# Hybrid attention block with modulated norms and a routed 32-expert MLP

A Trainium2 kernel in Tile, and a series of changes to it. Each change is traced through the code, then its result is given.

The kernel normalizes and modulates 512 rows and 256 context rows, projects them, runs two attention branches and then a routed MLP with up to 128 gathered rows per expert, with a guarded path for larger counts. Most matrix products split fp32 operands into a float32r high part and a remainder; before the MLP, weights pass through the `wraw`, `wh` and `wl` slots of the pool `wp`. TensorE accumulates in PSUM, ScalarE and VectorE evacuate and post-process, GpSimd takes side arithmetic and indirect DMAs, and most weights arrive on the SP queue. Deferred TensorE work sits in the list `late` until `flush` emits it. Tile derives every semaphore from tile accesses; a tile takes its slot at its first write and frees it after its last access.

## The inputs

The reference program's inputs, by name, type and shape:

~~~text
x: float32 [1, 512, 1024]
c: float32 [1, 1024]
ctx: float32 [1, 256, 1024]
c_ctx: float32 [1024]
w_ada: float32 [1, 1024, 6144]
b_ada: float32 [1, 6144]
norm_attn: float32 [1, 1024]
w_in: float32 [1, 1024, 4352]
q_norm_a: float32 [1, 64]
k_norm_a: float32 [1, 64]
q_norm_b: float32 [1, 64]
k_norm_b: float32 [1, 64]
lambda_q1: float32 [1, 64]
lambda_k1: float32 [1, 64]
lambda_q2: float32 [1, 64]
lambda_k2: float32 [1, 64]
subln_b: float32 [1, 128]
w_oa: float32 [1, 512, 1024]
w_ob: float32 [1, 512, 1024]
w_out: float32 [1, 1024, 1024]
norm_mlp: float32 [1, 1024]
router_w: float32 [1, 1024, 32]
router_b: float32 [1, 32]
w_gate: float32 [1, 32, 1024, 1024]
b_gate: float32 [1, 32, 1024]
w_up: float32 [1, 32, 1024, 1024]
b_up: float32 [1, 32, 1024]
w_down: float32 [1, 32, 1024, 1024]
b_down: float32 [1, 32, 1024]
~~~

## The kernel

This version passes the check below. Parts that the changes do not touch are left out, as marked.

~~~python
import math
from contextlib import ExitStack
import concourse.bass as bass
import concourse.tile as tile
from concourse import mybir
from concourse._compat import with_exitstack
FT = mybir.dt.float32
FR = mybir.dt.float32r
BF = mybir.dt.bfloat16
I32 = mybir.dt.int32
AF = mybir.ActivationFunctionType
OP = mybir.AluOpType
AX = mybir.AxisListType.X
PSUM = bass.MemoryType.PSUM
DRAM = bass.MemoryType.DRAM
T, TC, D, E = 512, 256, 1024, 32
NK = D // 128
HD = 64
EPS, SUBLN_EPS = 1e-6, 1e-5
LAM_INIT = 0.2
LIMIT, ALPHA = 7.0, 1.702
G_MAX = LIMIT / (1.0 + math.exp(-ALPHA * LIMIT))
QA, KA, VA, QB, KB, VB, GA, GB = 0, 512, 640, 768, 1280, 1792, 2304, 3328
@with_exitstack
def tile_hybrid_block(
    ctx: ExitStack, tc: tile.TileContext,
    x, c, ctx_in, c_ctx, w_ada, b_ada, norm_attn, w_in, q_norm_a, k_norm_a, q_norm_b, k_norm_b,
    lambda_q1, lambda_k1, lambda_q2, lambda_k2, subln_b, w_oa, w_ob, w_out, norm_mlp,
    router_w, router_b, w_gate, b_gate, w_up, b_up, w_down, b_down, rope_c, rope_s, out,
):
    nc = tc.nc
    PE, ACT, DVE, POOL, SP = nc.tensor, nc.scalar, nc.vector, nc.gpsimd, nc.sync
    x2, cx2, out2 = x[0], ctx_in[0], out[0]
    w_ada, b_ada, w_in, w_oa, w_ob, w_out = w_ada[0], b_ada, w_in[0], w_oa[0], w_ob[0], w_out[0]
    w_gate, w_up, w_down = w_gate[0], w_up[0], w_down[0]
    dram = ctx.enter_context(tc.tile_pool(name="dram", bufs=1, space=DRAM))
    h2d = dram.tile([T, D], FT, name="h2d")
    const = ctx.enter_context(tc.tile_pool(name="const", bufs=1))
    def open_pool(name, side=None, space=None, stack=None):
        s = stack if stack is not None else ctx
        kw = {}
        if side:
            kw["side"] = side
        if space:
            kw["space"] = space
        return s.enter_context(tc.tile_pool(name=name, bufs=1, **kw))
    def mm(o, l, r, start, stop):
        PE.matmul(o, l, r, start=start, stop=stop)
    def rep(ap, n):
        return ap[:, None, :].to_broadcast([ap.shape[0], n, ap.shape[1]])
    def col(ap, n):
        return ap[:, :, None].to_broadcast([ap.shape[0], ap.shape[1], n])
    jp = const.tile([128, 128], I32, name="jp")
    POOL.iota(jp, pattern=[[1, 128]], base=0, channel_multiplier=-1)
    ident = const.tile([128, 128], FT, name="ident")
    DVE.tensor_scalar(ident, jp, 0.0, None, op0=OP.is_equal)
    identr = const.tile([128, 128], FR, name="identr")
    DVE.tensor_scalar(identr, jp, 0.0, None, op0=OP.is_equal)
    before = const.tile([128, 128], BF, name="before")
    DVE.tensor_scalar(before, jp, 0.0, None, op0=OP.is_gt)
    ones_b = const.tile([128, 128], BF, name="ones_b")
    DVE.memset(ones_b, 1.0)
    ones_f = const.tile([128, 128], FT, name="ones_f")
    DVE.memset(ones_f, 1.0)
    iota_e = const.tile([128, E], FT, name="iota_e")
    POOL.iota(iota_e, pattern=[[1, E]], base=0, channel_multiplier=0, allow_small_or_imprecise_dtypes=True)
    slots1 = const.tile([128, 128], FT, name="slots1")
    POOL.iota(slots1, pattern=[[1, 128]], base=1, channel_multiplier=0, allow_small_or_imprecise_dtypes=True)
    aux = const.tile([128, 4, 2, E], FT, name="aux")
    POOL.iota(aux[:, :, 0], pattern=[[128, 4], [0, E]], base=-T, channel_multiplier=1,
              allow_small_or_imprecise_dtypes=True)
    rkm = const.tile([128, 4, E], FT, name="rkm")
    Wov = const.tile([128, 4, E], FT, name="Wov")
    ones_e = const.tile([128, E], FT, name="ones_e")
    DVE.memset(ones_e, 1.0)
    cmax = const.tile([128, 1], I32, name="cmax")
    sil = const.tile([128, 2, NK], FT, name="sil")
    silr = const.tile([128, NK, 4], FR, name="silr")
    wst = ExitStack()
    wp = open_pool("wp", "left", stack=wst)
    right = ExitStack()
    base = open_pool("base", "right", stack=right)
    gA = [base.tile([128, 4, T], FT, name=f"g{j}") for j in range(2)]
    yA = base.tile([128, 4, T], FT, name="y")
    rsq = base.tile([128, 4, 16], FT, name="rsq")
    gsub = base.tile([128, 1], FT, name="gsub")
    nlam = base.tile([128, 1], FT, name="nlam")
    cp = open_pool("cp", "right", stack=right)
    cTH = cp.tile([128, NK, TC], FR, name="cH")
    cTL = cp.tile([128, NK, TC], FR, name="cL")
    hst = ExitStack()
    hp = open_pool("hp", "right", stack=hst)
    hTH = hp.tile([128, NK, T], FR, name="hTH")
    hraw = [hp.tile([128, T], FT, name=f"l{k}") for k in range(NK)]
    rst = ExitStack()
    rop = open_pool("rop", "right", stack=rst)
    rope = rop.tile([128, 4, 2, 4, HD], FT, name="rope")
    gains = rop.tile([128, 4, HD], FT, name="gains")
    def load_raw(ap, a, b):
        raw = wp.tile([128, a, b], FT, name="wraw", bufs=3)
        SP.dma_start(raw, ap)
        return raw
    def split_w(raw, sub=None):
        a, b = raw.shape[1], raw.shape[2]
        h = wp.tile([128, a, b], FR, name="wh", bufs=4)
        l = wp.tile([128, a, b], FR, name="wl", bufs=4)
        ACT.copy(h, raw)
        (sub or DVE).tensor_sub(l, raw, h)
        return h, l
    def load_w(ap, a, b, sub=None):
        return split_w(load_raw(ap, a, b), sub)
    def rsqrt(pool, v, y, n, bufs=2):
        t = pool.tile([128, n], FT, name=f"rs_t{n}", bufs=bufs)
        DVE.tensor_scalar(y.bitcast(I32), v.bitcast(I32), 1, None, op0=OP.logical_shift_right)
        DVE.tensor_scalar(y.bitcast(I32), y.bitcast(I32), -1.0, float(0x5F3759DF), op0=OP.mult, op1=OP.add)
        for _ in range(3):
            DVE.scalar_tensor_tensor(t, y, -0.5, y, op0=OP.mult, op1=OP.mult)
            DVE.tensor_mul(t, t, v)
            DVE.scalar_tensor_tensor(y, t, 1.5, y, op0=OP.add, op1=OP.mult)
    start, pst = ExitStack(), ExitStack()
    sp = open_pool("sp", "left", stack=start)
    ps = open_pool("ps0", space=PSUM, stack=pst)
    cr = sp.tile([40, 128], FT, name="cr")
    SP.dma_start(cr[0:8], c.rearrange("o (k p) -> (o k) p", p=128))
    SP.dma_start(cr[8:16], c_ctx.rearrange("(k p) -> k p", p=128))
    SP.dma_start(cr[16:24], norm_attn.rearrange("o (k p) -> (o k) p", p=128))
    SP.dma_start(cr[24:40], b_ada[:, 0:2 * D].rearrange("o (k p) -> (o k) p", p=128))
    xin = sp.tile([128, 4, D], FT, name="xin")
    cin = sp.tile([128, 2, D], FT, name="cin")
    p_cols = ps.tile([128, 64], FT, name="pc", bufs=1)
    PE.transpose(p_cols[:, :40], cr, ident[:40, :40])
    cols = sp.tile([128, 40], FT, name="cols")
    DVE.tensor_copy(cols, p_cols[:, :40])
    s2 = sil.rearrange("p a k -> p (a k)")
    ACT.activation(s2, cols[:, 0:16], AF.Tanh, scale=0.5)
    DVE.tensor_scalar(s2, s2, 0.5, 0.5, op0=OP.mult, op1=OP.add)
    DVE.tensor_mul(s2, s2, cols[:, 0:16])
    sil4 = sp.tile([128, NK, 4], FT, name="sil4")
    DVE.memset(sil4, 0.0)
# ... lines 140 to 143 left out
    ms = sp.tile([128, 8], FT, name="ms")
    rr = sp.tile([128, 8], FT, name="rr")
    def normalized(src, nt, o):
        v, r = ms[:, o:o + nt], rr[:, o:o + nt]
        junk = sp.tile([128, D], FT, name="junk", bufs=1)
        for i in range(nt):
            ACT.activation(junk, src[:, i], AF.Square, scale=1.0 / 32.0, accum_out=v[:, i:i + 1])
        DVE.tensor_scalar(v, v, EPS, None, op0=OP.add)
        rsqrt(sp, v, r, nt)
        for i in range(nt):
            DVE.tensor_scalar(src[:, i], src[:, i], r[:, i:i + 1], None, op0=OP.mult)
    for j, g in enumerate((q_norm_a, k_norm_a, q_norm_b, k_norm_b)):
        POOL.dma_start(gains[:, j], g.to_broadcast([128, HD]))
    rc0 = sp.tile([128, 4, HD], FT, name="rc0")
    rs0 = sp.tile([128, 4, HD], FT, name="rs0")
    POOL.dma_start(rc0, rope_c.rearrange("(i p) d -> p i d", p=128))
    POOL.dma_start(rs0, rope_s.rearrange("(i p) d -> p i d", p=128))
    POOL.dma_start(gsub, subln_b.rearrange("o p -> p o"))
    lv = sp.tile([128, 4, HD], FT, name="lv")
    for j, g in enumerate((lambda_q1, lambda_k1, lambda_q2, lambda_k2)):
        POOL.dma_start(lv[:, j], g.to_broadcast([128, HD]))
    for j in range(4):
        POOL.tensor_mul(rope[:, j, 0], rc0, rep(gains[:, j], 4))
        g2 = gains[:, j].rearrange("p (d two) -> p d two", two=2)
        s4 = rs0.rearrange("p i (d two) -> p i d two", two=2)
        o2 = rope[:, j, 1].rearrange("p i (d two) -> p i d two", two=2)
        for a in range(2):
            POOL.tensor_mul(o2[:, :, :, a], s4[:, :, :, a], rep(g2[:, :, 1 - a], 4))
    def channels(ps, src, nt, k, dst, bufs):
        p = ps.tile([128, 4, 128], FT, name="ptr", bufs=bufs)
        for i in range(nt):
            PE.transpose(p[:, i], src[:, i, k * 128:(k + 1) * 128], ident)
        ACT.copy(dst, p[:, :nt].rearrange("p i t -> p (i t)"))
    p_mod = ps.tile([128, 4, 512], FT, name="pmod")
    for k in range(NK):
        for hf in range(2):
            raw = sp.tile([128, 1, D], FT, name="araw", bufs=4)
            SP.dma_start(raw[:, 0], w_ada[k * 128:(k + 1) * 128, hf * D:(hf + 1) * D])
            if hf == 0:
                for n in range(2):
# ... lines 184 to 191 left out
        if k == 0:
            for i in range(4):
                SP.dma_start(xin[:, i], x2[i * 128:(i + 1) * 128])
        if k == 3:
            normalized(xin, 4, 0)
# ... lines 197 to 199 left out
    def group_aps(c0, width):
        return [w_in[kc * 256:(kc + 1) * 256, c0:c0 + width].rearrange("(a p) c -> p a c", p=128) for kc in range(4)]
    def load_group(c0, width):
        return [load_w(ap, 2, width) for ap in group_aps(c0, width)]
    raw_kva = [load_raw(ap, 2, 256) for ap in group_aps(KA, 256)[:3]]
    for i in range(2):
        SP.dma_start(cin[:, i], cx2[i * 128:(i + 1) * 128])
    modr = sp.tile([4, 4, 512], FT, name="junk", bufs=1)
    p_mc = ps.tile([128, 16, 4], FT, name="pc", bufs=1)
    for n in range(4):
        (ACT.copy if n % 2 else DVE.tensor_copy)(modr[:, n], p_mod[0:4, n])
        for j in range(4 * n, 4 * n + 4):
            PE.transpose(p_mc[:, j], modr[:, n, (j % 4) * 128:(j % 4 + 1) * 128], ident[:4, :4])
    mc = sp.tile([128, 16, 2, 2], FT, name="mc")
    DVE.tensor_copy(mc.rearrange("p j a b -> p j (a b)"), p_mc)
    md = sp.tile([128, 16, 2], FT, name="md")
# ... lines 216 to 218 left out
    Ac = sp.tile([128, NK, 2], FT, name="Ac")
    DVE.scalar_tensor_tensor(Ac, md[:, 8:16], 1.0, col(cols[:, 16:24], 2), op0=OP.add, op1=OP.mult)
    pst.close()
    def modulated(raw, k, w, H, L):
        n = raw.shape[1]
        h = sp.tile([128, 512], FT, name="h32", bufs=2)
        ACT.activation(H, raw, AF.Identity, bias=Bc[:, k, w:w + 1], scale=Ac[:, k, w:w + 1])
        POOL.tensor_scalar(h[:, :n], raw, Ac[:, k, w:w + 1], Bc[:, k, w:w + 1], op0=OP.mult, op1=OP.add)
        DVE.tensor_sub(L(), h[:, :n], H)
    hTL = []
    def low(k):
        hTL.append(hp.tile([128, T], FR, name=f"l{k}"))
        return hTL[k]
    def rows(i, k):
        if i < 4:
            return hTH[:, k, i * 128:(i + 1) * 128], hTL[k][:, i * 128:(i + 1) * 128]
        return cTH[:, k, (i - 4) * 128:(i - 3) * 128], cTL[:, k, (i - 4) * 128:(i - 3) * 128]
    def product3(p, h, l, wh, wl, first, last):
        mm(p, h, wh, first, False)
        mm(p, h, wl, False, False)
        mm(p, l, wh, False, last)
    def product3g(p, wh, wl, h, l, first, last):
        mm(p, wh, h, first, False)
        mm(p, wl, h, False, False)
        mm(p, wh, l, False, last)
    late = []
    def flush(n=0):
        while len(late) > n:
            late.pop(0)()
    def row_product(p, ws, width, i, ks):
        for k in ks:
            wh, wl = ws[k // 2][0][:, k % 2], ws[k // 2][1][:, k % 2]
            h, l = rows(i, k)
            product3(p[:, :width], h, l, wh, wl, k == 0, k == NK - 1)
    def project(ps, ws, width, tiles, done, lag=1, then=None):
        out = None
        for i in tiles:
            p = ps.tile([128, 512], FT, name="pp", bufs=6)
            row_product(p, ws, width, i, range(NK))
            if i == tiles[-1] and then:
                out = then()
            late.append(done(i, p))
            flush(lag)
        return out
    def qk_post(pp, p, nh, j, i, is_q, bufs=2):
        n = nh * HD
        src = p[:, :n]
        sq = pp.tile([128, 512], FT, name="sq", bufs=bufs)
        ACT.activation(sq[:, :n], src, AF.Square, scale=0.125)
        v = pp.tile([128, nh], FT, name=f"v{nh}", bufs=2)
        DVE.reduce_sum(v, sq[:, :n].rearrange("p (h d) -> p h d", d=HD), axis=AX)
        DVE.tensor_scalar(v, v, EPS, None, op0=OP.add)
        r = pp.tile([128, nh], FT, name=f"y{nh}", bufs=2)
        rsqrt(pp, v, r, nh)
        s3 = src.rearrange("p (h d) -> p h d", d=HD)
        o = pp.tile([128, 512], FT, name="qr", bufs=2)
# ... lines 275 to 277 left out
        else:
            DVE.tensor_mul(o3, s3, col(r, HD))
            s3 = o3
        if i >= 4:
            DVE.tensor_mul(o3, s3, rep(gains[:, j], nh))
            return o3
        m4 = sq[:, :n].rearrange("p (h d two) -> p h d two", two=2, d=HD // 2)
        s4 = s3.rearrange("p h (d two) -> p h d two", two=2)
        S = rope[:, j, 1, i].rearrange("p (d two) -> p d two", two=2)
        for a in range(2):
            DVE.tensor_mul(m4[:, :, :, a], s4[:, :, :, 1 - a], rep(S[:, :, a], nh))
        DVE.tensor_mul(o3, s3, rep(rope[:, j, 0, i], nh))
        DVE.tensor_add(o[:, :n], o[:, :n], sq[:, :n])
        return o3
    def split2(dst, src):
        ACT.copy(dst[:, :, 0], src)
        POOL.tensor_sub(dst[:, :, 1], src, dst[:, :, 0])
    def heads_transposed(ps, src, dst, i):
        for hh in range(2):
            pt = ps.tile([128, 4, 128], FR, name="ptr", bufs=2)
            for h in range(4):
                PE.transpose(pt[:, h], src[:, 4 * hh + h].rearrange("p a d -> p (a d)"), identr)
            ACT.copy(dst[:, 4 * hh:4 * hh + 4, i * 128:(i + 1) * 128], pt)
    pj = ExitStack()
    ps = open_pool("psA", space=PSUM, stack=pj)
    p_kva = [ps.tile([128, 512], FT, name="pp", bufs=6) for _ in range(6)]
    w_kva = []
    for kc in range(4):
# ... lines 306 to 310 left out
        if kc == 1:
            normalized(cin, 2, 4)
            craw = sp.tile([128, NK, TC], FT, name="xin")
# ... lines 314 to 319 left out
    le = sp.tile([128, 2], FT, name="le")
    lp = sp.tile([128, 2, HD], FT, name="lp")
    for a in range(2):
        DVE.tensor_mul(lp[:, a], lv[:, 2 * a], lv[:, 2 * a + 1])
    DVE.reduce_sum(le, lp, axis=AX)
    ACT.activation(le, le, AF.Exp)
    DVE.tensor_sub(nlam, le[:, 1:2], le[:, 0:1])
    DVE.tensor_scalar(nlam, nlam, LAM_INIT, None, op0=OP.subtract)
    DVE.tensor_scalar(gsub, gsub, 1.0 - LAM_INIT, None, op0=OP.mult)
    start.close()
    a_stack = ExitStack()
    ap_ = open_pool("ap", "right", stack=a_stack)
    QTA = [base.tile([128, 4, T], FR, name=f"g{2 + j}") for j in range(2)]
    KHA = ap_.tile([128, 2, T + TC], FR, name="KHA")
    KLA = ap_.tile([128, 2, T + TC], FR, name="KLA")
    VAs = ap_.tile([128, 6, 2, 128], FR, name="VAs")
    pp = open_pool("pp", "right", stack=pj)
    def qa_done(i, p):
        o = qk_post(pp, p, 8, 0, i, True)
        q2 = pp.tile([128, 8, 2, HD], FR, name="q2", bufs=2)
        split2(q2, o)
        def pe():
            for hh in range(2):
                pt = ps.tile([128, 4, 128], FR, name="ptr", bufs=2)
                for h in range(4):
                    PE.transpose(pt[:, h], q2[:, 4 * hh + h].rearrange("p a d -> p (a d)"), identr)
                ACT.copy(QTA[hh][:, :, i * 128:(i + 1) * 128], pt)
        return pe
    def kva_done(i, p):
        v3 = p[:, 128:256].rearrange("p (h d) -> p h d", d=HD)
        ACT.copy(VAs[:, i, :, 0:HD], v3)
        DVE.tensor_sub(VAs[:, i, :, HD:], v3, VAs[:, i, :, 0:HD])
        o = qk_post(pp, p, 2, 1, i, False)
        o4 = o[:, :, None, :].to_broadcast([128, 2, 2, HD])
        k2 = pp.tile([128, 2, 2, 2, HD], FR, name="k2", bufs=4)
        ACT.copy(k2[:, 0], o4)
        POOL.tensor_sub(k2[:, 1], o4, k2[:, 0])
        def pe():
            pt = ps.tile([128, 2, 2, 128], FR, name="ptr", bufs=2)
            for hl in range(2):
                for h in range(2):
                    PE.transpose(pt[:, hl, h], k2[:, hl, h].rearrange("p a d -> p (a d)"), identr)
            ACT.copy(KHA[:, :, i * 128:(i + 1) * 128], pt[:, 0])
            ACT.copy(KLA[:, :, i * 128:(i + 1) * 128], pt[:, 1])
        return pe
    w_qa = load_group(QA, 512)
    for i in range(3):
        late.append(kva_done(i, p_kva[i]))
    for i in range(4):
        p = ps.tile([128, 512], FT, name="pp", bufs=6)
# ... lines 370 to 375 left out
    def gate_raws(c0, m):
        return load_raw(w_in[:, c0 + m * 128:c0 + (m + 1) * 128].rearrange("(k p) c -> p k c", p=128), NK, 128)
# ... lines 378 to 390 left out
    fill = gates(lambda m: ps.tile([128, T], FT, name="pp", bufs=6) if m == 0 else ps.tile([128, T], FT, name="pg", bufs=1),
# ... lines 392 to 399 left out
    def scores(ps, tp, q_of, kh, kl, rs, P, sm):
        S = ps.tile([128, 768], FT, name="S", bufs=2, padded_shape=[128, 1024])
        for n0, n1 in ((0, 512), (512, 768)):
            mm(S[:, n0:n1], q_of[0], kh[:, n0:n1], True, False)
            mm(S[:, n0:n1], q_of[1], kl[:, n0:n1], False, True)
        mx = tp.tile([128, 1], FT, name="mx", bufs=4)
        DVE.reduce_max(mx, S, axis=AX)
        nb = tp.tile([128, 1], FT, name="nb", bufs=4)
        DVE.tensor_scalar(nb, mx, rs, -1.0, op0=OP.mult, op1=OP.mult)
        ACT.activation(P, S, AF.Exp, bias=nb, scale=rs, accum_out=sm)
    def p_transposed(ps, Ps, kp):
        pt = ps.tile([128, 2, 256], FT, name="pt", bufs=2)
        for a in range(2):
            for qi in range(2):
                kt = 2 * kp + a
                PE.transpose(pt[:, a, qi * 128:(qi + 1) * 128], Ps[qi][:, kt * 128:(kt + 1) * 128], ident)
        return pt
    class UnitA:
        def __init__(self, qp, h):
            self.qp, self.h, self.kv, self.P, self.t = qp, h, h // 4, [], []
        def scores(self, qi):
            i, h = self.qp * 2 + qi, self.h
            P = tp.tile([128, 768], FT, name="P", bufs=6)
            sm = tp.tile([128, 1], FT, name="sm", bufs=4)
            qT = QTA[h // 4][:, h % 4, i * 128:(i + 1) * 128]
            scores(ps, tp, (qT, qT), KHA[:, self.kv], KLA[:, self.kv], rsq[:, i, h:h + 1], P, sm)
            r = tp.tile([128, 1], FT, name="r", bufs=4)
            DVE.reciprocal(r, sm)
            ACT.activation(P, P, AF.Copy, scale=r)
            self.P.append(P)
        def transpose(self, kp):
            pt = p_transposed(ps, self.P, kp)
            H = tp.tile([128, 2, 256], FR, name="ptH", bufs=3)
            L = tp.tile([128, 2, 256], FR, name="ptL", bufs=3)
            ACT.copy(H, pt)
            DVE.tensor_sub(L, pt, H)
            self.t.append((H, L))
        def values(self, kp):
            if kp == 0:
                self.yp = ps.tile([128, 256], FT, name="yp", bufs=1, padded_shape=[128, 512])
            H, L = self.t[kp]
            for a in range(2):
                kt = 2 * kp + a
                mm(self.yp, VAs[:, kt, self.kv], H[:, a], kt == 0, False)
                mm(self.yp, VAs[:, kt, self.kv], L[:, a], False, kt == 5)
        def end(self):
            tmp = tp.tile([64, 256], FT, name="ytmp", bufs=2)
            ACT.copy(tmp, self.yp[64:128])
            o = (self.h % 2) * 64
            DVE.tensor_add(yA[o:o + 64, self.h // 2, self.qp * 256:(self.qp + 1) * 256], self.yp[0:64], tmp)
# ... lines 450 to 474 left out
    acc = [gv.tile([128, D], FT, name=f"acc{j}") for j in range(2)]
    b_stack = ExitStack()
    bp = open_pool("bp", "left", stack=b_stack)
    KTB = bp.tile([128, 8, T + TC], FR, name="KTB")
    VBt = bp.tile([128, 6, 512], FT, name="VBt")
# ... lines 480 to 482 left out
    def kb_done(i, p):
        o = qk_post(pp, p, 8, 3, i, False, 1)
        k2 = pp.tile([128, 8, 2, HD], FR, name="q2", bufs=2)
        split2(k2, o)
        return lambda: heads_transposed(ps, k2, KTB, i)
    def vb_done(i, p):
        ACT.copy(VBt[:, i], p)
        return lambda: None
    def qb_done(i, p):
        o = qk_post(pp, p, 8, 2, i, True, 1)
        POOL.tensor_copy(QBt[:, i], o.rearrange("p h d -> p (h d)"))
        return lambda: None
    w = project(ps, load_group(KB, 512), 512, range(6), kb_done, then=lambda: load_group(VB, 512))
    w = project(ps, w, 512, range(6), vb_done, then=lambda: load_group(QB, 512))
    QBt = cp.tile([128, 4, 512], FT, name="cH")
    project(ps, w, 512, range(4), qb_done)
    flush()
    gB = [base.tile([128, 4, T], FT, name=f"g{2 + j}") for j in range(2)]
    fill = gates(lambda m: ps.tile([128, T], FT, name="pp", bufs=6), GB, gB, DVE)
# ... lines 502 to 505 left out
    def ada_begin(a, j):
        POOL.memset(a, 0.0)
        SP.dma_start(a[0:1], b_ada[:, (2 + j) * D:(3 + j) * D])
    def ada_rest(a, j, k):
        raw = load_raw(w_ada[k * 128:(k + 1) * 128, (2 + j) * D:(3 + j) * D].rearrange("p (o d) -> p o d", o=1), 1, D)
        DVE.scalar_tensor_tensor(a, raw[:, 0], sil[:, 0, k:k + 1], a, op0=OP.mult, op1=OP.add)
    def ada_end(ps, a, scale):
        for n in range(2):
            ns = slice(n * 512, (n + 1) * 512)
            p = ps.tile([128, 512], FT, name="po", bufs=2)
            mm(p, ones_f, a[:, ns], True, True)
            ACT.activation(a[:, ns], p, AF.Copy, scale=scale)
# ... lines 518 to 528 left out
    def out_raw(w, m2):
        return load_raw(w[:, m2 * 256:(m2 + 1) * 256].rearrange("(k p) c -> p k c", p=128), 4, 256)
# ... lines 531 to 545 left out
    acc.append(ac.tile([128, D], FT, name="ac"))
# ... lines 547 to 550 left out
    yAH = tp.tile([128, 4, T], FR, name="yAH")
    yAL = tp.tile([128, 4, T], FR, name="yAL")
    s1 = tp.tile([128, 16], FT, name="s1")
    yv = ps.tile([128, 512], FT, name="yv", bufs=1)
    yp, pv = yv[:, 0:256], yv[:, 256:272]
    def queries(u):
        h, i0 = u.h, 2 * u.qp
        q4 = QBt[:, i0:i0 + 2, h * 128:(h + 1) * 128].rearrange("p i (m d) -> p m i d", m=2)
        qds = [tp.tile([128, 2, 2, 2, HD], FR, name=f"qd{hl}", bufs=1) for hl in range(2)]
# ... lines 560 to 563 left out
        def pe():
            u.q = []
            for hl in range(2):
                QT = tp.tile([128, 2, 256], FR, name=f"qt{hl}", bufs=2)
                pq = ps.tile([128, 4, 128], FR, name="pt", bufs=2)
                for j in range(4):
                    PE.transpose(pq[:, j], qds[hl][:, j // 2, j % 2].rearrange("p a d -> p (a d)"), identr)
                ACT.copy(QT.rearrange("p m t -> p (m t)"), pq.rearrange("p i t -> p (i t)"))
                u.q.append(QT)
        return pe
    class UnitB:
        def __init__(self, h, qp):
            self.h, self.qp, self.P, self.t, self.pm = h, qp, [], [], []
        def scores(self, qi, m):
            i, h = self.qp * 2 + qi, self.h
            P = tp.tile([128, 768], FT, name="P", bufs=5)
            if m == 0:
                self.pm, self.sm = [], tp.tile([128, 1], FT, name="sm", bufs=4)
            sums = s1[:, 4 * h + i:4 * h + i + 1]
            sl = slice(qi * 128, (qi + 1) * 128)
            rcol = 8 + 2 * h + m
            kt = KTB[:, 2 * h + m]
            scores(ps, tp, (self.q[0][:, m, sl], self.q[1][:, m, sl]), kt, kt, rsq[:, i, rcol:rcol + 1], P,
                   self.sm if m else sums)
            self.pm.append(P)
            if m:
                r = tp.tile([128, 1], FT, name="r2", bufs=4)
                DVE.reciprocal(r, self.sm)
                DVE.scalar_tensor_tensor(r, sums, nlam, r, op0=OP.mult, op1=OP.mult)
                DVE.scalar_tensor_tensor(self.pm[0], P, r, self.pm[0], op0=OP.mult, op1=OP.add)
                self.P.append(self.pm[0])
        def transpose(self, kp):
            pt = p_transposed(ps, self.P, kp)
            F = tp.tile([128, 2, 256], FT, name="ptF", bufs=3)
            ACT.copy(F, pt)
            self.t.append(F)
        def values(self, kp):
            for a in range(2):
                kt = 2 * kp + a
                mm(yp, VBt[:, kt, self.h * 128:(self.h + 1) * 128], self.t[kp][:, a], kt == 0, kt == 5)
        def end(self):
            h, qp = self.h, self.qp
            if qp == 0:
                yBt[h] = tp.tile([128, T], FT, name="yB", bufs=1)
            ACT.copy(yBt[h][:, qp * 256:(qp + 1) * 256], yp)
            sq = tp.tile([128, 256], FT, name="sqB", bufs=1)
            ACT.activation(sq, yp, AF.Square)
            def pe():
                for qi in range(2):
                    i = qp * 2 + qi
                    mm(pv[:, 4 * h + i:4 * h + i + 1], sq[:, qi * 128:(qi + 1) * 128], ones_f[:, 0:1], True, True)
                if qp:
                    subln(h)
            late.append(pe)
    yBt = {}
    def subln(h):
        hs = slice(4 * h, 4 * h + 4)
        v = tp.tile([128, 4], FT, name="v4", bufs=2)
        t = tp.tile([128, 4], FT, name="t4", bufs=2)
# ... lines 623 to 625 left out
        def pe():
            p = ps.tile([128, T], FT, name="pt", bufs=2)
            for i in range(4):
                mm(p[:, i * 128:(i + 1) * 128], t[:, i:i + 1].to_broadcast([128, 128]), ident, True, True)
            y = yBt[h]
            DVE.scalar_tensor_tensor(y, y, gsub, p, op0=OP.mult, op1=OP.mult)
            ACT.copy(yBH[:, h], y)
            DVE.tensor_sub(yBL[:, h], y, yBH[:, h])
        late.append(pe)
    def merge_a(m, p):
        g = gA[m // 4][:, m % 4]
        DVE.scalar_tensor_tensor(g, g, 1.0, p, op0=OP.add, op1=OP.mult)
# ... lines 638 to 642 left out
    fill = out_products(lambda m: ps.tile([128, T], FT, name="pg", bufs=1), w_oa, yAH, yAL, merge_a, POOL)
    q_first()
    yBH = cp.tile([128, 4, T], FR, name="cL")
    yBL = base.tile([128, 4, T], FR, name="y")
    prev = None
    n_ada = 0
    for j, u in enumerate(units + [None]):
        if u:
            u.scores(0, 0)
            u.scores(0, 1)
            ada_rest(acc[2], 2, j)
# ... lines 654 to 682 left out
    def merge_b(m, p):
# ... lines 684 to 686 left out
        if m % 4 == 3:
            j = m // 4
            h = base.tile([128, 4, T], FR, name=f"g{j}")
            l = base.tile([128, 4, T], FR, name="g2") if j else cp.tile([128, 4, T], FR, name="cH")
# ... lines 691 to 695 left out
    for _ in out_products(lambda m: ps.tile([128, 768], FT, name="S", bufs=2, padded_shape=[128, 1024])[:, :T],
# ... lines 697 to 700 left out
    f1 = ExitStack()
    fp = open_pool("fp", "left", stack=f1)
    rp = open_pool("rp", "right", stack=right)
    ps = open_pool("psH", space=PSUM, stack=f1)
    x1 = fp.tile([128, 4, D], FT, name="x1")
    gm_bc = rp.tile([128, 2, D], FT, name="raw1")[:, 0]
    for i in range(4):
        POOL.dma_start(x1[:, i], x2[i * 128:(i + 1) * 128])
    ga_bc, sh_bc, sc_bc = acc
    nm = fp.tile([128, D], FT, name="nm")
    POOL.dma_start(nm, norm_mlp.to_broadcast([128, D]))
    rw = fp.tile([128, NK, E], FT, name="rw")
    POOL.dma_start(rw, router_w[0].rearrange("(k p) e -> p k e", p=128))
    rb = fp.tile([128, E], FT, name="rb")
    POOL.dma_start(rb, router_b.to_broadcast([128, E]))
    ada_begin(gm_bc, 3)
    def routed(i):
        xi = x1[:, i]
        ms = fp.tile([128, 1], FT, name="ms2", bufs=2)
        r = fp.tile([128, 1], FT, name="r1", bufs=2)
        h2 = fp.tile([128, D], FT, name="h2", bufs=2)
        ACT.activation(h2, xi, AF.Square, scale=1.0 / 32.0, accum_out=ms)
        DVE.tensor_scalar(ms, ms, EPS, None, op0=OP.add)
        rsqrt(fp, ms, r, 1)
        DVE.scalar_tensor_tensor(h2, xi, r, sc_bc, op0=OP.mult, op1=OP.mult)
        DVE.tensor_add(h2, h2, sh_bc)
        ACT.dma_start(h2d[i * 128:(i + 1) * 128], h2)
        POOL.dma_start(out2[i * 128:(i + 1) * 128], xi)
        lg = fp.tile([128, E], FT, name="lg", bufs=2)
        mk = fp.tile([128, E], FT, name="mk", bufs=2)
        m8 = fp.tile([128, 8], FT, name="m8", bufs=2)
        hT = fp.tile([128, NK, 128], FT, name="hT", bufs=2)
        def transposes():
            pt = ps.tile([128, NK, 128], FT, name="pt", bufs=1)
            for k in range(NK):
                PE.transpose(pt[:, k], h2[:, k * 128:(k + 1) * 128], ident)
            ACT.copy(hT, pt)
        def logits():
            pl = ps.tile([128, E], FT, name="pl", bufs=2)
            for k in range(NK):
                mm(pl, hT[:, k], rw[:, k], k == 0, k == NK - 1)
            DVE.tensor_add(lg, pl, rb)
            DVE.max(m8, lg)
            gt = fp.tile([128, E], FT, name="gt", bufs=2)
            eq = fp.tile([128, E], FT, name="eq", bufs=2)
            need = fp.tile([128, 1], FT, name="need", bufs=2)
            DVE.tensor_scalar(gt, lg, m8[:, 3:4], None, op0=OP.is_gt)
            DVE.tensor_scalar(eq, lg, m8[:, 3:4], None, op0=OP.is_equal)
            DVE.reduce_sum(need, gt, axis=AX)
            DVE.tensor_scalar(need, need, -1.0, 4.0, op0=OP.mult, op1=OP.add)
            sc = fp.tile([128, E], FT, name="scn", bufs=2)
            DVE.tensor_tensor_scan(sc, ones_e, eq, 0.0, op0=OP.mult, op1=OP.add)
            DVE.scalar_tensor_tensor(eq, sc, need, eq, op0=OP.is_le, op1=OP.mult)
            mkb = const.tile([128, E], BF, name="mkb", bufs=4)
            DVE.tensor_add(mkb, gt, eq)
            masks.append(mkb)
            DVE.tensor_add(mk, gt, eq)
        def ranks():
            pr = ps.tile([128, E], FT, name="pl", bufs=2)
            mm(pr, before, masks[i], True, i == 0)
            for j in range(i):
                mm(pr, ones_b, masks[j], False, j == i - 1)
            nv = fp.tile([128, 1], FT, name="nv", bufs=2)
            DVE.tensor_scalar(nv, m8[:, 0:1], -1.0, None, op0=OP.mult)
            ex = fp.tile([128, E], FT, name="ex", bufs=2)
            ACT.activation(ex, lg, AF.Exp, bias=nv)
            DVE.tensor_mul(ex, ex, mk)
            sm = fp.tile([128, 1], FT, name="sme", bufs=2)
            DVE.reduce_sum(sm, ex, axis=AX)
            DVE.reciprocal(sm, sm)
            W = aux[:, i, 1]
            DVE.tensor_scalar(W, ex, sm, None, op0=OP.mult)
            DVE.scalar_tensor_tensor(rkm[:, i], pr, 1.0, mk, op0=OP.add, op1=OP.mult)
            DVE.scalar_tensor_tensor(Wov[:, i], rkm[:, i], 128.5, W, op0=OP.is_gt, op1=OP.mult)
        return transposes, logits, ranks
    def out_group(n):
        return [load_w(w_out[kc * 256:(kc + 1) * 256, n * 512:(n + 1) * 512].rearrange("(a p) c -> p a c", p=128), 2, 512)
                for kc in range(4)]
    masks, stages = [], []
    ws = out_group(0)
    for n in range(2):
        ns = slice(n * 512, (n + 1) * 512)
        for i in range(4):
            p = ps.tile([128, 512], FT, name="po", bufs=2)
# ... lines 785 to 788 left out
            if n == 0 and i == 0:
                ada_end(ps, acc[0], 0.5)
                ada_end(ps, acc[1], 1.0)
                ada_end(ps, acc[2], 1.0)
                DVE.scalar_tensor_tensor(sc_bc, sc_bc, 1.0, nm, op0=OP.add, op1=OP.mult)
            if n == 0 and i == 3:
                ws = out_group(1)
            t = fp.tile([128, 512], FT, name="xt", bufs=2)
# ... lines 797 to 816 left out
    gm_last = kp.tile([128, D], FT, name="gmk")
# ... lines 818 to 822 left out
    bias = ep.tile([64, 3, D], FR, name="bias")
    for j, b in enumerate((b_gate, b_up, b_down)):
        braw = ep.tile([32, D], FT, name="xg0")
# ... lines 826 to 830 left out
    sel = ep.tile([64, 64], FR, name="sel")
# ... lines 832 to 834 left out
    for b in range(2):
        t = ep.tile([128, D], FT, name=f"xg{b}")
# ... lines 837 to 849 left out
    def ahead(n):
        while len(ready) < n and at_block[0] < len(order):
            w, e, cs = order[at_block[0]]
            pool, tag = places[at_block[0] % len(places)]
            raw = pool.tile([128, 2, D], FT, name=tag)
            SP.dma_start(raw, w[e, cs * 256:(cs + 1) * 256].rearrange("(a p) f -> p a f", p=128))
            wh = ep.tile([128, 2, D], FR, name="wh", bufs=4)
            ACT.copy(wh, raw)
            wl = ep.tile([128, 2, D], FR, name="wl", bufs=3)
            DVE.tensor_sub(wl, raw, wh)
            ready.append((wh, wl))
            at_block[0] += 1
    def product(p, H, L):
        for cs in range(4):
            ahead(1)
            wh, wl = ready.pop(0)
            for a in range(2):
                k = 2 * cs + a
                for lhs, rhs in ((H, wh), (L, wh), (H, wl)):
                    for n in range(2):
                        ns = slice(n * 512, (n + 1) * 512)
                        mm(p[:, ns], lhs[:, k], rhs[:, a, ns], False, k == NK - 1 and rhs is wl)
            ahead(2)
    def transposed(src):
        pt = ps.tile([128, NK, 128], FT, name="pt", bufs=1)
        for k in range(NK):
            PE.transpose(pt[:, k], src[:, k * 128:(k + 1) * 128], ident)
        H = ep.tile([128, NK, 128], FR, name="tH", bufs=3)
        L = ep.tile([128, NK, 128], FR, name="tL", bufs=3)
        ACT.copy(H, pt)
        DVE.tensor_sub(L, pt, H)
        return H, L
    def placed(e):
        pi = ps.tile([128, NK, 128], FT, name="pt", bufs=1)[:, 0, 0:2]
        for i in range(4):
            oh = ep.tile([128, 128], FT, name="oh", bufs=2)
            POOL.tensor_scalar(oh, slots1, rkm[:, i, e:e + 1], None, op0=OP.is_equal)
            mm(pi, oh, aux[:, i, :, e], i == 0, i == 3)
        ix = ep.tile([128, 1], I32, name="ix", bufs=4)
        w = ep.tile([128, 1], FT, name="wsl", bufs=4)
        DVE.tensor_scalar(ix, pi[:, 0:1], float(T), None, op0=OP.add)
        DVE.tensor_copy(w, pi[:, 1:2])
        return ix, w
    def gathered(e):
        place[e] = placed(e)
        POOL.indirect_dma_start(
            out=xg[e % 2], out_offset=None, in_=h2d,
            in_offset=bass.IndirectOffsetOnAxis(ap=place[e][0][:, 0:1], axis=0), bounds_check=T - 1, oob_is_err=False)
    def biased(p, e, j):
        for n in range(2):
            ns = slice(n * 512, (n + 1) * 512)
            mm(p[:, ns], sel[:, e:e + 1].to_broadcast([64, 128]), bias[:, j, ns], True, False)
    def down(e, act):
        H, L = act
        py = ps.tile([128, D], FT, name="py", bufs=1)
        biased(py, e, 2)
        product(py, H, L)
        y = ep.tile([128, D], FT, name="ya", bufs=2)
        DVE.scalar_tensor_tensor(y, py, place[e][1], gm_bc, op0=OP.mult, op1=OP.mult)
        POOL.indirect_dma_start(
            out=out2, out_offset=bass.IndirectOffsetOnAxis(ap=place[e][0][:, 0:1], axis=0),
            in_=y, in_offset=None, bounds_check=T - 1, oob_is_err=False, compute_op=OP.add)
# ... lines 912 to 914 left out
    XT = transposed(xg[0])
    prev = None
    for e in range(E):
        H, L = XT
        pg = ps.tile([128, D], FT, name="pg", bufs=1)
# ... lines 920 to 923 left out
        g = ep.tile([128, D], FT, name="g", bufs=1)
# ... lines 925 to 927 left out
        if e + 1 < E:
            XT = transposed(xg[(e + 1) % 2])
        pu = ps.tile([128, D], FT, name="pu", bufs=1)
        biased(pu, e, 1)
        product(pu, H, L)
        u = ep.tile([128, D], FT, name="u", bufs=1)
# ... lines 934 to 936 left out
        if e == 0:
            pr = ps.tile([128, NK, 128], FT, name="pt", bufs=1)[:, 0, 0:E]
            for j in range(4):
                mm(pr, ones_b, masks[j], j == 0, j == 3)
            cm = ep.tile([128, 1], FT, name="cm")
# ... lines 942 to 947 left out
    with tc.If(count > 128):
# ... lines 949 to 951 left out
        xT = vp.tile([128, NK, T], FT, name="xT")
        acc = vp.tile([128, 4, D], FT, name="accv")
        POOL.memset(acc, 0.0)
        now = vp.tile([128, 1], FT, name="now")
        DVE.memset(now, 0.0)
        for i in range(4):
            t = vp.tile([128, D], FT, name="vt", bufs=2)
            SP.dma_start(t, h2d[i * 128:(i + 1) * 128])
            p = ps.tile([128, NK, 128], FT, name="vpt")
# ... lines 961 to 963 left out
        with tc.For_i(0, E, 1) as e:
            gw = vp.tile([128, NK, D], FT, name="gw")
            uw = vp.tile([128, NK, D], FT, name="uw")
            dw = vp.tile([128, NK, D], FT, name="dw")
            for wt, w in ((gw, w_gate), (uw, w_up), (dw, w_down)):
                SP.dma_start(wt, w[bass.ds(e, 1)].rearrange("o (k p) f -> p (o k) f", p=128))
            gb = vp.tile([128, 3, D], FT, name="gb")
            for j, b in enumerate((b_gate, b_up, b_down)):
                SP.dma_start(gb[:, j], b[0][bass.ds(e, 1)].to_broadcast([128, D]))
            m = vp.tile([128, E], FT, name="vm")
            DVE.tensor_scalar(m, iota_e, now, None, op0=OP.is_equal)
            DVE.tensor_scalar(now, now, 1.0, None, op0=OP.add)
            for i in range(4):
                wc = vp.tile([128, 1], FT, name="wc", bufs=2)
                wm = vp.tile([128, E], FT, name="wm", bufs=2)
# ... lines 979 to 981 left out
                for j, wt in enumerate((gw, uw)):
                    p = ps.tile([128, D], FT, name=f"vp{j}")
# ... lines 984 to 987 left out
                    t = vp.tile([128, D], FT, name=f"vg{j}")
# ... lines 989 to 992 left out
                s = vp.tile([128, D], FT, name="vs")
# ... lines 994 to 997 left out
                p = ps.tile([128, NK, 128], FT, name="vpt")
                for k in range(NK):
                    PE.transpose(p[:, k], u[:, k * 128:(k + 1) * 128], ident)
                aT = vp.tile([128, NK, 128], FT, name="aT")
                ACT.copy(aT, p)
                p = ps.tile([128, D], FT, name="vp0")
# ... lines 1004 to 1007 left out
                DVE.tensor_add(u, p, gb[:, 2])
                DVE.scalar_tensor_tensor(acc[:, i], u, wc, acc[:, i], op0=OP.mult, op1=OP.add)
        for i in range(4):
            DVE.tensor_mul(acc[:, i], acc[:, i], gm_bc)
            POOL.dma_start(out2[i * 128:(i + 1) * 128], acc[:, i], accum_op=OP.add)
        vs.close()
_INS = ["x", "c", "ctx", "c_ctx", "w_ada", "b_ada", "norm_attn", "w_in", "q_norm_a", "k_norm_a", "q_norm_b",
        "k_norm_b", "lambda_q1", "lambda_k1", "lambda_q2", "lambda_k2", "subln_b", "w_oa", "w_ob", "w_out",
        "norm_mlp", "router_w", "router_b", "w_gate", "b_gate", "w_up", "b_up", "w_down", "b_down"]
_OUTS = [((1, 512, 1024), "float32")]
def _rope_tables():
    import numpy as np
    rows, gw, pairs = 512 // 64, 64, 16
    row = np.repeat(np.arange(rows, dtype=np.float32), gw)
    colm = np.tile(np.arange(gw, dtype=np.float32), rows)
    inv = (np.float32(1.0) / np.float32(10000.0) ** (np.arange(pairs, dtype=np.float32) / np.float32(pairs))).astype(np.float32)
    ang = np.concatenate([row[:, None] * inv, colm[:, None] * inv], axis=-1).astype(np.float32)
    c, s = np.cos(ang), np.sin(ang)
    c2 = np.repeat(c, 2, axis=1)
    s2 = np.stack([-s, s], axis=-1).reshape(rows * gw, 64)
    return np.ascontiguousarray(c2, np.float32), np.ascontiguousarray(s2, np.float32)
def kernel(**inputs):
    import numpy as _np
    import concourse.bacc as _bacc
    import concourse.tile as _tile
    from concourse import mybir as _mybir
    from concourse.bass_utils import run_bass_kernel_spmd as _run
    nc = _bacc.Bacc("TRN2", target_bir_lowering=False, num_devices=1)
    arrays, args = {}, []
    feed = [(n, _np.ascontiguousarray(inputs[n])) for n in _INS]
    feed += list(zip(("rope_c", "rope_s"), _rope_tables()))
    for name, a in feed:
        arrays[f"in_{name}_dram"] = a
        args.append(nc.dram_tensor(f"in_{name}_dram", a.shape, _mybir.dt.from_np(a.dtype), kind="ExternalInput").ap())
    for i, (shape, dtype) in enumerate(_OUTS):
        dt = _mybir.dt.from_np(_np.dtype(dtype))
        args.append(nc.dram_tensor(f"out_{i}_dram", shape, dt, kind="ExternalOutput").ap())
    with _tile.TileContext(nc) as tc:
        tile_hybrid_block(tc, *args)
    r = _run(nc, [arrays], core_ids=[0])
    got = tuple(r.results[0][f"out_{i}_dram"] for i in range(len(_OUTS)))
    return got[0]
~~~

## The check

Each version is built for the chip and then run in the instruction-level simulator with its race detector on. The run must end, and the outputs must be finite and agree with the reference within bounds. A version can fail by a data race (a PSUM bank conflict among them), a semaphore race, a deadlock, NaN or inf, wrong values, a read of memory that it has not written, or a refusal by the build. The simulator fills memory that was never written with NaN and refuses most reads of bytes that still belong to an earlier tile. Tile gives a tile its slot at its first write; tiles of one tag take their slots in the order in which the code first writes them, while other ready work may be reordered; a deadlock over slots is found when the kernel is built.

## Change 1, to the kernel above

~~~diff
--- before.py
+++ after.py
@@ -26,7 +26,7 @@
     ctx: ExitStack, tc: tile.TileContext,
     x, c, ctx_in, c_ctx, w_ada, b_ada, norm_attn, w_in, q_norm_a, k_norm_a, q_norm_b, k_norm_b,
     lambda_q1, lambda_k1, lambda_q2, lambda_k2, subln_b, w_oa, w_ob, w_out, norm_mlp,
-    router_w, router_b, w_gate, b_gate, w_up, b_up, w_down, b_down, rope_c, rope_s, out,
+    router_w, router_b, w_gate, b_gate, w_up, b_up, w_down, b_down, rows_in, chans_in, rope_in, out,
 ):
     nc = tc.nc
     PE, ACT, DVE, POOL, SP = nc.tensor, nc.scalar, nc.vector, nc.gpsimd, nc.sync
@@ -120,17 +120,20 @@
     start, pst = ExitStack(), ExitStack()
     sp = open_pool("sp", "left", stack=start)
     ps = open_pool("ps0", space=PSUM, stack=pst)
-    cr = sp.tile([40, 128], FT, name="cr")
-    SP.dma_start(cr[0:8], c.rearrange("o (k p) -> (o k) p", p=128))
-    SP.dma_start(cr[8:16], c_ctx.rearrange("(k p) -> k p", p=128))
-    SP.dma_start(cr[16:24], norm_attn.rearrange("o (k p) -> (o k) p", p=128))
-    SP.dma_start(cr[24:40], b_ada[:, 0:2 * D].rearrange("o (k p) -> (o k) p", p=128))
+    cr = sp.tile([41, 128], FT, name="cr")
+    SP.dma_start(cr, rows_in)
+    chans = sp.tile([128, 8, HD], FT, name="chans")
+    ACT.dma_start(chans, chans_in.to_broadcast([128, 8 * HD]).rearrange("p (j d) -> p j d", d=HD))
+    rt = sp.tile([128, 2, 4, HD], FT, name="rt")
+    ACT.dma_start(rt, rope_in.rearrange("p (a i d) -> p a i d", a=2, i=4))
+    DVE.tensor_copy(gains, chans[:, 0:4])
     xin = sp.tile([128, 4, D], FT, name="xin")
     cin = sp.tile([128, 2, D], FT, name="cin")
     p_cols = ps.tile([128, 64], FT, name="pc", bufs=1)
-    PE.transpose(p_cols[:, :40], cr, ident[:40, :40])
-    cols = sp.tile([128, 40], FT, name="cols")
-    DVE.tensor_copy(cols, p_cols[:, :40])
+    PE.transpose(p_cols[:, :41], cr, ident[:41, :41])
+    cols = sp.tile([128, 41], FT, name="cols")
+    DVE.tensor_copy(cols, p_cols[:, :41])
+    DVE.tensor_scalar(gsub, cols[:, 40:41], 1.0 - LAM_INIT, None, op0=OP.mult)
     s2 = sil.rearrange("p a k -> p (a k)")
     ACT.activation(s2, cols[:, 0:16], AF.Tanh, scale=0.5)
     DVE.tensor_scalar(s2, s2, 0.5, 0.5, op0=OP.mult, op1=OP.add)
@@ -152,20 +155,18 @@
         rsqrt(sp, v, r, nt)
         for i in range(nt):
             DVE.tensor_scalar(src[:, i], src[:, i], r[:, i:i + 1], None, op0=OP.mult)
-    for j, g in enumerate((q_norm_a, k_norm_a, q_norm_b, k_norm_b)):
-        POOL.dma_start(gains[:, j], g.to_broadcast([128, HD]))
-    rc0 = sp.tile([128, 4, HD], FT, name="rc0")
-    rs0 = sp.tile([128, 4, HD], FT, name="rs0")
-    POOL.dma_start(rc0, rope_c.rearrange("(i p) d -> p i d", p=128))
-    POOL.dma_start(rs0, rope_s.rearrange("(i p) d -> p i d", p=128))
-    POOL.dma_start(gsub, subln_b.rearrange("o p -> p o"))
-    lv = sp.tile([128, 4, HD], FT, name="lv")
-    for j, g in enumerate((lambda_q1, lambda_k1, lambda_q2, lambda_k2)):
-        POOL.dma_start(lv[:, j], g.to_broadcast([128, HD]))
+    le = sp.tile([128, 2], FT, name="le")
+    lp = sp.tile([128, 2, HD], FT, name="lp")
+    for a in range(2):
+        DVE.tensor_mul(lp[:, a], chans[:, 4 + 2 * a], chans[:, 5 + 2 * a])
+    DVE.reduce_sum(le, lp, axis=AX)
+    ACT.activation(le, le, AF.Exp)
+    DVE.tensor_sub(nlam, le[:, 1:2], le[:, 0:1])
+    DVE.tensor_scalar(nlam, nlam, LAM_INIT, None, op0=OP.subtract)
     for j in range(4):
-        POOL.tensor_mul(rope[:, j, 0], rc0, rep(gains[:, j], 4))
+        POOL.tensor_mul(rope[:, j, 0], rt[:, 0], rep(gains[:, j], 4))
         g2 = gains[:, j].rearrange("p (d two) -> p d two", two=2)
-        s4 = rs0.rearrange("p i (d two) -> p i d two", two=2)
+        s4 = rt[:, 1].rearrange("p i (d two) -> p i d two", two=2)
         o2 = rope[:, j, 1].rearrange("p i (d two) -> p i d two", two=2)
         for a in range(2):
             POOL.tensor_mul(o2[:, :, :, a], s4[:, :, :, a], rep(g2[:, :, 1 - a], 4))
@@ -317,15 +318,6 @@
         modulated(craw[:, k], k, 1, cTH[:, k], lambda: cTL[:, k])
         for i in (4, 5):
             row_product(p_kva[i], w_kva, 256, i, [k])
-    le = sp.tile([128, 2], FT, name="le")
-    lp = sp.tile([128, 2, HD], FT, name="lp")
-    for a in range(2):
-        DVE.tensor_mul(lp[:, a], lv[:, 2 * a], lv[:, 2 * a + 1])
-    DVE.reduce_sum(le, lp, axis=AX)
-    ACT.activation(le, le, AF.Exp)
-    DVE.tensor_sub(nlam, le[:, 1:2], le[:, 0:1])
-    DVE.tensor_scalar(nlam, nlam, LAM_INIT, None, op0=OP.subtract)
-    DVE.tensor_scalar(gsub, gsub, 1.0 - LAM_INIT, None, op0=OP.mult)
     start.close()
     a_stack = ExitStack()
     ap_ = open_pool("ap", "right", stack=a_stack)
@@ -1023,9 +1015,8 @@
     inv = (np.float32(1.0) / np.float32(10000.0) ** (np.arange(pairs, dtype=np.float32) / np.float32(pairs))).astype(np.float32)
     ang = np.concatenate([row[:, None] * inv, colm[:, None] * inv], axis=-1).astype(np.float32)
     c, s = np.cos(ang), np.sin(ang)
-    c2 = np.repeat(c, 2, axis=1)
-    s2 = np.stack([-s, s], axis=-1).reshape(rows * gw, 64)
-    return np.ascontiguousarray(c2, np.float32), np.ascontiguousarray(s2, np.float32)
+    t = np.stack([np.repeat(c, 2, axis=1), np.stack([-s, s], axis=-1).reshape(rows * gw, 64)])
+    return np.ascontiguousarray(t.reshape(2, 4, 128, 64).transpose(2, 0, 1, 3).reshape(128, 512), np.float32)
 def kernel(**inputs):
     import numpy as _np
     import concourse.bacc as _bacc
@@ -1035,14 +1026,21 @@
     nc = _bacc.Bacc("TRN2", target_bir_lowering=False, num_devices=1)
     arrays, args = {}, []
     feed = [(n, _np.ascontiguousarray(inputs[n])) for n in _INS]
-    feed += list(zip(("rope_c", "rope_s"), _rope_tables()))
+    flat = {n: _np.reshape(inputs[n], -1) for n in _INS if inputs[n].size <= 6144}
+    feed += [
+        ("rows", _np.concatenate([flat["c"], flat["c_ctx"], flat["norm_attn"], flat["b_ada"][:2048],
+                                  flat["subln_b"]]).reshape(41, 128)),
+        ("chans", _np.concatenate([flat[n] for n in ("q_norm_a", "k_norm_a", "q_norm_b", "k_norm_b", "lambda_q1",
+                                                     "lambda_k1", "lambda_q2", "lambda_k2")]).reshape(1, 512)),
+        ("rope", _rope_tables()),
+    ]
     for name, a in feed:
         arrays[f"in_{name}_dram"] = a
         args.append(nc.dram_tensor(f"in_{name}_dram", a.shape, _mybir.dt.from_np(a.dtype), kind="ExternalInput").ap())
     for i, (shape, dtype) in enumerate(_OUTS):
         dt = _mybir.dt.from_np(_np.dtype(dtype))
         args.append(nc.dram_tensor(f"out_{i}_dram", shape, dt, kind="ExternalOutput").ap())
-    with _tile.TileContext(nc) as tc:
+    with _tile.TileContext(nc, schedule_with_timeline_sim=True) as tc:
         tile_hybrid_block(tc, *args)
     r = _run(nc, [arrays], core_ids=[0])
     got = tuple(r.results[0][f"out_{i}_dram"] for i in range(len(_OUTS)))
~~~

The change packs the small vectors and the rope tables on the host into `rows_in`, `chans_in` and `rope_in`, computes `gsub` and `nlam` earlier, and builds with `schedule_with_timeline_sim=True`. Two things are to be checked: whether each slice of `cr`, `chans` and `rt` holds the vector its readers expect, and whether every tile gets its slot in the order the new scheduling gives.

`_np.concatenate` lays `rows` out as `c` (rows 0 to 7), `c_ctx` (8 to 15), `norm_attn` (16 to 23), `b_ada[:2048]` (24 to 39) and `subln_b` (row 40). `PE.transpose(p_cols[:, :41], cr, ident[:41, :41])` turns row r into column r, inside the 64 columns of `p_cols`, so `cols[:, 0:16]`, `cols[:, 16:24]` and `cols[:, 40:41]` hold what their readers name. `chans` has the four norms at 0 to 3, copied to `gains`, and the lambdas at 4 to 7, so `4 + 2 * a` and `5 + 2 * a` pair q1 with k1 and q2 with k2. `transpose(2, 0, 1, 3)` orders the tables p, a, i, d: table row `i * 128 + p` lands in `rt` at partition p, index i.

`cr`, `chans`, `rt`, `le` and `lp` are each the only tile of their tag, so none waits for a slot. In `pc`, `DVE.tensor_copy(cols, p_cols[:, :41])` precedes the first write of `p_mc`. `gsub` and `nlam` lie in `base`, which outlives `start.close()`. For all other tags the code still fixes the order of first writes and the accessors that free a slot; the option reorders only ready work, so no new circle can form.

Verdict: it passes the check.

Result: the version passed the check.

## Change 2, to the kernel above

~~~diff
--- before.py
+++ after.py
@@ -650,7 +650,8 @@
         if u:
             u.scores(0, 0)
             u.scores(0, 1)
-            ada_rest(acc[2], 2, j)
+            for a in (1, 2):
+                ada_rest(acc[a], a, j)
         flush()
         next(fill, None)
         if prev:
~~~

The change calls `ada_rest` for `acc[1]` as well as `acc[2]` in each pass of the loop over `units` that has a unit. Two things are to be checked: whether `acc[1]` receives each of its `NK` terms exactly once over the whole kernel, and whether each added `load_raw` finds one of the three `wraw` slots free through readers that precede it in the code.

`ada_rest(a, j, k)` adds `raw[:, 0]` times `sil[:, 0, k:k + 1]`, the k-th of `NK` = 8 row blocks of `w_ada`. A `UnitB` covers one of four heads (512 columns of `VBt`, 128 each) and one of two values of `qp`, so the loop has eight passes with a unit, and `ada_rest(acc[1], 1, j)` adds blocks 0 to 7. The kernel above passes the check, and there `ada_end(ps, acc[1], 1.0)` already turns `acc[1]` into the complete shift `sh_bc`, so its eight blocks are in it without this loop. The diff removes no call that feeds `acc[1]`. It therefore collects 16 terms: with b for the `b_ada` row and S for the eight-block sum, `sh_bc` becomes b + 2S where b + S is needed.

Each added `load_raw` has one reader, the `DVE.scalar_tensor_tensor` on the following line, so its `wraw` slot frees without later code.

`DVE.tensor_add(h2, h2, sh_bc)` puts the surplus S into every row. `h2` feeds both the router logits and, through `h2d`, the rows the experts gather, so `out` is finite and wrong.

Verdict: it gives wrong values.

Result: the version gave wrong values.

~~~text
output 0 (1, 512, 1024): relative error 1.431e-01 (under 2e-2 is asked for); farthest at (0, 256, 424): 4.080964088439941 for -2.6495718955993652
~~~

## Change 3, to the kernel above

~~~diff
--- before.py
+++ after.py
@@ -729,14 +729,15 @@
         lg = fp.tile([128, E], FT, name="lg", bufs=2)
         mk = fp.tile([128, E], FT, name="mk", bufs=2)
         m8 = fp.tile([128, 8], FT, name="m8", bufs=2)
-        hT = fp.tile([128, NK, 128], FT, name="hT", bufs=2)
+        hT = fp.tile([128, NK, 128], FT, name="hT", bufs=1)
         def transposes():
             pt = ps.tile([128, NK, 128], FT, name="pt", bufs=1)
             for k in range(NK):
                 PE.transpose(pt[:, k], h2[:, k * 128:(k + 1) * 128], ident)
             ACT.copy(hT, pt)
         def logits():
-            pl = ps.tile([128, E], FT, name="pl", bufs=2)
+            py = ps.tile([128, D], FT, name="py", bufs=1)
+            pl = py[:, 0:E]
             for k in range(NK):
                 mm(pl, hT[:, k], rw[:, k], k == 0, k == NK - 1)
             DVE.tensor_add(lg, pl, rb)
@@ -756,7 +757,7 @@
             masks.append(mkb)
             DVE.tensor_add(mk, gt, eq)
         def ranks():
-            pr = ps.tile([128, E], FT, name="pl", bufs=2)
+            pr = ps.tile([128, D], FT, name="py", bufs=1)[:, 512:512 + E]
             mm(pr, before, masks[i], True, i == 0)
             for j in range(i):
                 mm(pr, ones_b, masks[j], False, j == i - 1)
~~~

The change gives `hT` one buffer instead of two and moves the PSUM results of `logits` and `ranks` from the `pl` tag to halves of a single-buffered `py` tile. Two things are to be checked: whether `logits` of one row tile precedes `transposes` of the next in code order, and whether each `py` tile's last reader precedes the next `py` tile's first write.

`hT` is written by `ACT.copy(hT, pt)` in `transposes` and read only by the eight matmuls of `logits`. The lines that call the stages are not printed, and the place holds without them. With one slot, the next row's `ACT.copy` waits for those eight matmuls. They need this row's `hT`, `rw` and a `py` slot. `masks` is filled in row order and `ranks` reads `masks[i]`, so the `py` tiles before theirs belong to earlier rows. Nothing among these waits for the next row's `hT`, so no circle closes in either call order.

Every call of `logits` or `ranks` takes its own `py` tile. In `logits` the first write is `mm(pl, hT[:, k], rw[:, k], k == 0, k == NK - 1)` at k = 0 and the only reader is `DVE.tensor_add(lg, pl, rb)`. In `ranks` the matmuls into `pr` end in one reader, the `DVE.scalar_tensor_tensor` into `rkm[:, i]`. Both readers stand in the same call as their writers, so each precedes the next `py` tile's first write. Column 512 is byte 2048, so `pr` lies wholly in the second bank and `pl` in the first; each group starts with its own start flag. Two one-bank `pl` slots become one two-bank `py` slot, so the bank count is unchanged.

Verdict: it passes the check.

Result: the version passed the check.
